# Two-layer decoder trunk: differential attention, retention, MLPs and gated embeddings

A Trainium2 kernel in Tile, and a series of changes to it. Each change is traced through the code, then its result is given.

The kernel runs 512 tokens of width 1024 through an attention layer and a retention layer, each followed by a squared-ReLU MLP and a gated per-layer embedding. The fp32 operands of the main products are split into a high and a low `F32R` part, and `mm3` sums three matmuls into a PSUM bank; the 8 banks are shared as 3 `mm`, 2 `s`, 2 `tr` and 1 `av`. `Weights` streams 128 x 1024 blocks through 3 raw and 5 split buffers, four blocks ahead of use, with its loads kept in program order on the sync queue. In the attention layer a sorted `plan` of positions interleaves projections, transposes, scores, value products and norms; elsewhere the code order is direct. Semaphores are generated from tile accesses, and slots of each tag are handed out at first writes in code order.

## The inputs

The reference program's inputs, by name, type and shape:

~~~text
x: float32 [1, 512, 1024]
p: float32 [2, 1, 512, 256]
norm_mix: float32 [2, 1024]
norm_mlp: float32 [2, 1024]
norm_pe: float32 [2, 1024]
a_w_qkv: float32 [1, 1024, 3072]
a_w_o: float32 [1, 1024, 1024]
a_g_q: float32 [1, 64]
a_g_k: float32 [1, 64]
a_lam_q1: float32 [1, 64]
a_lam_k1: float32 [1, 64]
a_lam_q2: float32 [1, 64]
a_lam_k2: float32 [1, 64]
a_g_sub: float32 [1, 128]
r_w_in: float32 [1, 1024, 6144]
r_w_out: float32 [1, 2048, 1024]
r_g_gn: float32 [1, 512]
mlp_w1: float32 [2, 1024, 4096]
mlp_w2: float32 [2, 4096, 1024]
pe_w_up: float32 [2, 256, 1024]
pe_w_gate: float32 [2, 1024, 1024]
~~~

## The kernel

This version passes the check below.

~~~python
import math
from contextlib import ExitStack
import numpy as np
import concourse.bass as bass
import concourse.tile as tile
from concourse import mybir
from concourse._compat import with_exitstack
F32 = mybir.dt.float32
F32R = mybir.dt.float32r
AF = mybir.ActivationFunctionType
ALU = mybir.AluOpType
AX = mybir.AxisListType
P = 128
T = 512
NT = T // P
D = 1024
KD = D // P
FF = 4096
PLE = 256
AH = 8
DH = 64
RH = 4
RDK = 256
RDV = 512
EPS = 1e-6
LAM_INIT = 0.8 - 0.6 * math.exp(-0.3 * 0)
MASK = 1e38
C_MIX, C_MLP, C_PE = 0, 16, 32
C_GQ, C_GK, C_GSUB, C_GGN, C_LAM = 48, 49, 50, 51, 55
N_SMALL = C_LAM + 256
RAW_BUFS, W_BUFS, SLOTS = 3, 5, 30
L_SCALE = 4
L_TURN = 6
L_S = 11
L_T = (23, 21, 21, 19)
L_HEAD = (16, 14, 16, 3)
L_KT = (3, 3, 3, 3)
L_AV = (4.5, 6.5, 5, 4)
L_N = 4
class Weights:
    def __init__(self, tc, pool, order, ahead):
        self.tc, self.nc, self.pool, self.order, self.ahead = tc, tc.nc, pool, order, ahead
        self.made = []
        self.at = 0
        self.lo_engines = (self.nc.vector,)
        self.parts = 1
        self.by_dma = False
    def load(self):
        nc = self.nc
        i = len(self.made)
        src = self.order[i]
        raw = self.pool.tile([P, 1024], F32, name=f"raw{i}", tag="raw", bufs=RAW_BUFS)
        hi = self.pool.tile([P, 1024], F32R, name=f"wh{i}", tag="wh", bufs=W_BUFS)
        lo = self.pool.tile([P, 1024], F32R, name=f"wl{i}", tag="wl", bufs=W_BUFS)
        if self.by_dma:
            self.tc.keep_in_program_order(nc.sync.dma_start(out=raw, in_=src))
            nc.scalar.copy(out=hi, in_=raw)
            nc.scalar.activation(out=lo, in_=raw, func=AF.Copy, scale=-1.0)
            nc.gpsimd.dma_start(out=lo, in_=raw, accum_op=ALU.add)
            self.made.append((hi, lo))
            return
        n = 1024 // self.parts
        for c in range(self.parts):
            s = slice(c * n, c * n + n)
            self.tc.keep_in_program_order(nc.sync.dma_start(out=raw[:, s], in_=src[:, s]))
            nc.scalar.copy(out=hi[:, s], in_=raw[:, s])
            m = n // len(self.lo_engines)
            for j, e in enumerate(self.lo_engines):
                r = slice(c * n + j * m, c * n + j * m + m)
                e.tensor_tensor(out=lo[:, r], in0=raw[:, r], in1=hi[:, r].bitcast(F32), op=ALU.subtract)
        self.made.append((hi, lo))
    def next(self):
        i = self.at
        self.at += 1
        while len(self.made) < min(i + 1 + self.ahead, len(self.order)):
            self.load()
        pair = self.made[i]
        self.made[i] = None
        return pair
@with_exitstack
def decoder_trunk(ctx: ExitStack, tc, xT, pT, small, dist, decay, ident,
                  w_v, w_qk, w_o, w_up0, w1_0, w2_0, w_g0,
                  w_rv, w_rqk, w_rg, w_ro, w_up1, w1_1, w2_1, w_g1, out):
    nc = tc.nc
    gp = ctx.enter_context(tc.tile_pool(name="gp", bufs=1))
    pp = ctx.enter_context(tc.tile_pool(name="pp", bufs=1, space=bass.MemoryType.PSUM))
    def psum(tag, bufs, name):
        return pp.tile([P, T], F32, name=name, tag=tag, bufs=bufs)
    def ps_mm(name):
        return psum("mm", 3, name)
    def ps_s(name):
        return psum("s", 2, name)
    def ps_tr(name):
        return psum("tr", 2, name)
    def ps_av(name):
        return psum("av", 1, name)
    def load(out, in_):
        tc.keep_in_program_order(nc.sync.dma_start(out=out, in_=in_))
    def slot(name, dt=F32):
        return gp.tile([P, T], dt, name=name, tag="slot", bufs=SLOTS)
    def gate_order(up, g):
        return [up[0], up[1]] + [g[i] for i in range(8)]
    order = []
    order += [w_v[i] for i in range(4)]
    order += [w_qk[i] for i in range(8)]
    order += [w_v[i] for i in range(4, 8)]
    order += [w_qk[i] for i in range(8, 16)]
    order += [w_o[i] for i in range(6)] + [w_up0[0], w_o[6], w_o[7], w_up0[1]]
    for c in range(4):
        order += [w1_0[8 * c + i] for i in range(8)]
        order += [w2_0[8 * c + i] for i in range(8)]
    order += [w_g0[i] for i in range(8)]
    for h in range(RH):
        order += [w_rv[4 * h + i] for i in range(4)]
        if h > 0:
            order += [w_ro[4 * h - 4 + i] for i in range(4)]
        order += [w_rqk[4 * h + i] for i in range(4)]
        order += [w_rg[4 * h + i] for i in range(4)]
    order += [w_up1[0], w_up1[1]]
    order += [w_ro[4 * RH - 4 + i] for i in range(4)]
    for c in range(4):
        order += [w1_1[8 * c + i] for i in range(8)]
        order += [w2_1[8 * c + i] for i in range(8)]
    order += [w_g1[i] for i in range(8)]
    W = Weights(tc, gp, order, W_BUFS - 1)
    def split_into(hi, lo, src, scale=None, lo_engine=None):
        e = lo_engine or nc.vector
        if scale is None:
            nc.scalar.copy(out=hi, in_=src)
            e.tensor_tensor(out=lo, in0=src, in1=hi.bitcast(F32), op=ALU.subtract)
        else:
            nc.scalar.activation(out=hi, in_=src, func=AF.Copy, scale=scale)
            nc.vector.scalar_tensor_tensor(
                out=lo, in0=src, scalar=scale, in1=hi.bitcast(F32), op0=ALU.mult, op1=ALU.subtract
            )
    def hilo(pool, name, src, shape=(P, T), tag=None, bufs=None, scale=None):
        tag = tag or name
        hi = pool.tile(list(shape), F32R, name=name + "h", tag=tag + "h", bufs=bufs)
        lo = pool.tile(list(shape), F32R, name=name + "l", tag=tag + "l", bufs=bufs)
        split_into(hi, lo, src, scale)
        return hi, lo
    def slots(name, src, scale=None, lo_engine=None):
        hi = slot(name + "h", F32R)
        lo = slot(name + "l", F32R)
        split_into(hi, lo, src, scale, lo_engine)
        return hi, lo
    def mm3(ps, a, b, start, stop):
        nc.tensor.matmul(ps, a[0], b[0], start=start, stop=False)
        nc.tensor.matmul(ps, a[0], b[1], start=False, stop=False)
        nc.tensor.matmul(ps, a[1], b[0], start=False, stop=stop)
    def cols(pair, *ix):
        return tuple(t[(slice(None), *ix)] for t in pair)
    def block(pair, k):
        return tuple(t.rearrange("p (a n) -> p a n", a=2)[:, k % 2, :] for t in pair)
    def token(pair, tt):
        return cols(pair, slice(tt * P, tt * P + P))
    def tiles(n, begin, unit, end, late=None, late_at=2):
        i = 0
        if late is not None:
            st = [begin(0), begin(1)]
            for j in range(2):
                for k in range(KD - 1):
                    if (j, k) == (1, late_at):
                        late[0]()
                    unit(st[j], j, k)
            for j in range(2):
                unit(st[j], j, KD - 1)
            late[1]()
            for j in range(2):
                end(st[j], j)
            i = 2
        for j in range(i, n):
            s = begin(j)
            for k in range(KD):
                unit(s, j, k)
            end(s, j)
    def make_z(src, gain_col, k, make=slot):
        zh = make(f"zh{gain_col}_{k}", F32R)
        zl = make(f"zl{gain_col}_{k}", F32R)
        split_into(zh, zl, src, sm[:, gain_col + k : gain_col + k + 1])
        return zh, zl
    def squares(acc, src, k, engine=None):
        if k == 0:
            tc.keep_in_program_order(nc.scalar.activation(out=acc, in_=src, func=AF.Square))
        else:
            sq = slot("sq")
            nc.scalar.activation(out=sq, in_=src, func=AF.Square)
            (engine or nc.gpsimd).tensor_tensor(out=acc, in0=acc, in1=sq, op=ALU.add)
    def inverse_rms(rs, ps, n):
        nc.scalar.activation(out=rs, in_=ps, func=AF.Sqrt, bias=eps, scale=1.0 / n)
        nc.vector.reciprocal(out=rs, in_=rs)
    def column_sums(ps, pair):
        nc.tensor.matmul(ps, ones_r, pair[0], start=True, stop=False)
        nc.tensor.matmul(ps, ones_r, pair[1], start=False, stop=True)
    def rs_rows(acc, name):
        rs = slot(name)
        st = {}
        def first():
            st["ps"] = ps_av(name + "p")
            column_sums(st["ps"], slots(name + "s", acc))
        def second():
            inverse_rms(rs, st["ps"], D)
        return (first, second), rs
    def rst_columns(acc, rst, name):
        ps = ps_tr(name)
        for tt in range(NT):
            nc.tensor.matmul(ps[:, tt : tt + 1], acc[:, tt * P : tt * P + P], ones[:, 0:1], start=True, stop=True)
        nc.vector.tensor_scalar(
            out=rst, in0=ps[:, 0:NT], scalar1=1.0 / D, scalar2=EPS, op0=ALU.mult, op1=ALU.add
        )
        nc.gpsimd.tensor_tensor(out=rst, in0=rst, in1=mhalf[:, 0:NT], op=ALU.pow)
    sm = gp.tile([P, N_SMALL], F32, name="sm")
    load(sm, small)
    eps = gp.tile([P, 1], F32, name="eps")
    nc.vector.memset(eps, EPS)
    ones = gp.tile([P, P], F32, name="ones")
    nc.vector.memset(ones, 1.0)
    ones_r = gp.tile([P, P], F32R, name="ones_r")
    nc.scalar.copy(out=ones_r, in_=ones)
    mhalf = gp.tile([P, 8], F32, name="mhalf")
    nc.vector.memset(mhalf, -0.5)
    warm = ps_tr("warm")
    for i in range(9):
        nc.tensor.matmul(warm[:, 0:P], ones, ones, start=True, stop=True)
    acc = slot("acc_a")
    z = []
    W.parts = 2
    for k in range(KD):
        t = slot(f"xin{k}")
        load(t, xT[k])
        z.append(make_z(t, C_MIX, k))
        if k % 2 == 0:
            W.load()
            W.parts = 1
        squares(acc, t, k)
    def up_unit(pu, wu, p, m):
        for j in range(2):
            o = (m % 4) * 256 + j * P
            mm3(pu, cols(wu[m // 4], slice(o, o + P)), p[j], j == 0, j == 1)
    dp = ctx.enter_context(tc.tile_pool(name="dp", bufs=1, space=bass.MemoryType.DRAM))
    up0 = dp.tile([KD // 2, P, 2, T], F32, name="up0")
    with tc.tile_pool(name="at", bufs=1) as ap:
        rst = ap.tile([P, NT], F32, name="rst")
        v = {}
        def put_v(ps, b, tt):
            for j in range(2):
                v[2 * b + j, tt] = hilo(
                    ap, f"v{b}{tt}{j}", ps[:, j * 256 : j * 256 + 256], shape=(P, 256), tag="v", bufs=10,
                    scale=rst[:, tt : tt + 1],
                )
        pv = [ps_mm(f"pv{tt}") if tt < 3 else ps_av(f"pv{tt}") for tt in range(NT)]
        for k in range(KD):
            if k % 2 == 0:
                w = W.next()
            for tt in range(NT):
                mm3(pv[tt], token(z[k], tt), block(w, k), k == 0, k == KD - 1)
        rst_columns(acc, rst, "prst0")
        W.by_dma = True
        idn = ap.tile([P, P], F32, name="idn")
        load(idn, ident)
        dst = ap.tile([P, T], F32, name="dst")
        load(dst, dist)
        tc.keep_in_program_order(nc.scalar.preload_act_table_set("natural_log_exp_and_others"))
        lp = ap.tile([P, 2, DH], F32, name="lp")
        lamv = sm[:, C_LAM : C_LAM + 256].rearrange("p (a b d) -> p a b d", a=2, b=2)
        nc.vector.tensor_tensor(out=lp, in0=lamv[:, :, 0, :], in1=lamv[:, :, 1, :], op=ALU.mult)
        ls = ap.tile([P, 2], F32, name="ls")
        nc.vector.tensor_reduce(out=ls, in_=lp, axis=AX.X, op=ALU.add)
        nc.scalar.activation(out=ls, in_=ls, func=AF.Exp)
        nlam = ap.tile([P, 1], F32, name="nlam")
        nc.vector.tensor_tensor(out=nlam, in0=ls[:, 1:2], in1=ls[:, 0:1], op=ALU.subtract)
        nc.vector.tensor_scalar(out=nlam, in0=nlam, scalar1=-LAM_INIT, scalar2=None, op0=ALU.add)
        gq = ap.tile([P, 1], F32, name="gq")
        nc.vector.tensor_scalar(out=gq, in0=sm[:, C_GQ : C_GQ + 1], scalar1=-(DH ** -0.5), scalar2=None, op0=ALU.mult)
        gk = sm[:, C_GK : C_GK + 1]
        gs = ap.tile([P, 1], F32, name="gs")
        nc.vector.tensor_scalar(out=gs, in0=sm[:, C_GSUB : C_GSUB + 1], scalar1=1.0 - LAM_INIT, scalar2=None, op0=ALU.mult)
        for tt in range(NT):
            put_v(pv[tt], 0, tt)
        qkt, res, eT, po, oT = {}, {}, {}, {}, {}
        aT, bias, mn, su = {}, {}, {}, {}
        def norm_qk(ps, g, tt):
            sq = slot("qks")
            nc.scalar.activation(out=sq, in_=ps, func=AF.Square, scale=rst[:, tt : tt + 1])
            t = slot("qkt")
            nc.scalar.activation(out=t, in_=ps, func=AF.Copy, scale=rst[:, tt : tt + 1])
            r = ap.tile([P, 8], F32, name="qkr", tag="qkr", bufs=3)
            nc.vector.tensor_reduce(out=r, in_=sq.rearrange("p (a d) -> p a d", a=8), axis=AX.X, op=ALU.add)
            nc.vector.tensor_scalar(out=r, in0=r, scalar1=1.0 / DH, scalar2=EPS, op0=ALU.mult, op1=ALU.add)
            y = ap.tile([P, 8], F32, name="qky", tag="qky", bufs=3)
            nc.scalar.activation(out=y, in_=r, func=AF.Ln)
            nc.scalar.activation(out=y, in_=y, func=AF.Exp, scale=-0.5)
            u = ap.tile([P, 8], F32, name="qku", tag="qku", bufs=3)
            nc.vector.tensor_tensor(out=u, in0=y, in1=y, op=ALU.mult)
            nc.vector.tensor_tensor(out=u, in0=u, in1=r, op=ALU.mult)
            nc.vector.tensor_scalar(out=u, in0=u, scalar1=-1.0, scalar2=-0.5, op0=ALU.add, op1=ALU.mult)
            nc.vector.tensor_tensor(out=u, in0=u, in1=y, op=ALU.mult)
            nc.vector.tensor_tensor(out=r, in0=u, in1=y, op=ALU.add)
            qkt[g, tt] = t, r
        def scale_qk(g, tt):
            t, r = qkt[g, tt]
            a = t.rearrange("p (a d) -> p a d", a=8)
            (
                nc.vector.tensor_tensor(
                    out=a, in0=a, in1=r.rearrange("p (a o) -> p a o", o=1).broadcast_to([P, 8, DH]), op=ALU.mult
                )
            )
        def turn_qk(g, tt):
            if tt == 0:
                for what in "qk":
                    for part in "hl":
                        res[g, what, part] = ap.tile(
                            [P, 2, T], F32R, name=f"{what}{part}{g}", tag=f"{what}{part}", bufs=2
                        )
            tf = qkt.pop((g, tt))[0]
            pt = ps_tr(f"ptqk{g}{tt}")
            for j in range(4):
                nc.tensor.transpose(pt[:, j * P : j * P + P], tf[:, j * P : j * P + P], idn)
            for n, (what, gain) in enumerate((("q", gq), ("k", gk))):
                split_into(
                    res[g, what, "h"][:, :, tt * P : tt * P + P],
                    res[g, what, "l"][:, :, tt * P : tt * P + P],
                    pt[:, 2 * n * P : 2 * n * P + 2 * P].rearrange("p (a n) -> p a n", a=2),
                    gain,
                )
        emptied = []
        def scores(g, i):
            n = P * (i + 1)
            joint = n <= T // 2
            pss = [ps_s(f"ps{g}{i}{c}") for c in range(2)] if joint else None
            made = []
            for j in range(2):
                h = 2 * g + j
                q = (res[g, "q", "h"][:, j, :], res[g, "q", "l"][:, j, :])
                k = (res[g, "k", "h"][:, j, :], res[g, "k", "l"][:, j, :])
                s = [pss[c][:, j * (T // 2) : j * (T // 2) + n] if joint else ps_s(f"ps{h}{i}{c}")[:, 0:n] for c in range(2)]
                for m in range(3):
                    for c in (0, 1) if m == 2 else (1, 0):
                        rows = slice(DH * c, DH * c + DH)
                        a = q[1 if m == 1 else 0][rows, i * P : i * P + P]
                        b = k[1 if m == 0 else 0][rows, 0:n]
                        p = nc.tensor.matmul(s[c], a, b, start=m == 0, stop=m == 2)
                        if (j if joint else 0, m, c) != (0, 0, 1):
                            tc.keep_in_program_order(p)
                        else:
                            for done in emptied:
                                tc.add_manual_dep(
                                    p.ins, done.ins.name,
                                    mybir.DependencyInfo(mybir.DependencyClass.Sync, mybir.DependencyReason.DATA),
                                    reason="the pair of banks",
                                )
                            emptied.clear()
                if joint:
                    made.append((h, s))
                else:
                    weigh(h, i, s)
            for h, s in made:
                weigh(h, i, s)
        def weigh(h, i, pss):
            if i == 0:
                bias[h] = ap.tile([P, T], F32, name="bias", tag="bias", bufs=2)
                nc.gpsimd.tensor_scalar(
                    out=bias[h], in0=dst, scalar1=2.0 ** (-8.0 * (h + 1) / AH), scalar2=0.0, op0=ALU.mult, op1=ALU.add
                )
                mn[h] = ap.tile([P, NT, 2], F32, name="mn", tag="mn", bufs=3)
                su[h] = ap.tile([P, NT, 2], F32, name="su", tag="su", bufs=3)
            n = P * (i + 1)
            es = (ap.tile([P, n], F32, name=f"e{i}", tag=f"e{i}", bufs=4), slot("es")[:, 0:n])
            for c in range(2):
                emptied.append(nc.vector.tensor_tensor_reduce(
                    out=es[c], in0=pss[c], in1=bias[h][:, T - n : T], op0=ALU.add, op1=ALU.min,
                    scale=1.0, scalar=3e38, accum_out=mn[h][:, i, c : c + 1],
                ))
                nc.scalar.activation(
                    out=es[c], in_=es[c], func=AF.Exp, scale=-1.0, bias=mn[h][:, i, c : c + 1],
                    accum_out=su[h][:, i, c : c + 1],
                )
            nc.vector.reciprocal(out=su[h][:, i, :], in_=su[h][:, i, :])
            nc.vector.tensor_scalar(
                out=es[1], in0=es[1], scalar1=su[h][:, i, 1:2], scalar2=nlam, op0=ALU.mult, op1=ALU.mult
            )
            nc.vector.scalar_tensor_tensor(
                out=es[0], in0=es[0], scalar=su[h][:, i, 0:1], in1=es[1], op0=ALU.mult, op1=ALU.add
            )
            eT[h, i] = es[0]
        def turn_a(h, kt):
            n = T - kt * P
            pt = ps_tr(f"pt{h}{kt}")
            for i in range(kt, NT):
                nc.tensor.transpose(pt[:, (i - kt) * P : (i - kt + 1) * P], eT[h, i][:, kt * P : kt * P + P], idn)
            aT[h, kt] = hilo(ap, f"aT{kt}", pt[:, 0:n], shape=(P, n), bufs=1 if kt < 2 else 2)
        def values(h, kt):
            if kt == 0:
                po[h] = ps_s(f"po{h}") if h == AH - 1 else ps_av(f"po{h}")
            j = h % 2
            mm3(
                po[h][:, kt * P : T], cols(v[h // 2, kt], slice(j * P, j * P + P)), aT.pop((h, kt)),
                kt == 0, kt == NT - 1,
            )
            if kt == NT - 1:
                sq = slot("osq")
                nc.scalar.activation(out=sq, in_=po[h], func=AF.Square)
                po[h] = po[h], sq, slots(f"osq{h}", sq, lo_engine=nc.gpsimd)
        def sub_norm(h):
            ps, sq, pair = po.pop(h)
            pn = ps_tr(f"pn{h}")
            column_sums(pn, pair)
            nc.scalar.activation(out=sq, in_=pn, func=AF.Ln, bias=eps, scale=1.0 / P)
            nc.scalar.activation(out=sq, in_=sq, func=AF.Exp, scale=-0.5)
            u = slot("osu")
            nc.scalar.activation(out=u, in_=sq, func=AF.Square)
            nc.vector.scalar_tensor_tensor(out=u, in0=pn, scalar=P * EPS, in1=u, op0=ALU.add, op1=ALU.mult)
            nc.gpsimd.tensor_scalar(out=u, in0=u, scalar1=-0.5 / P, scalar2=1.5, op0=ALU.mult, op1=ALU.add)
            nc.vector.scalar_tensor_tensor(out=sq, in0=ps, scalar=gs, in1=sq, op0=ALU.mult, op1=ALU.mult)
            nc.vector.tensor_tensor(out=sq, in0=sq, in1=u, op=ALU.mult)
            oT[h] = slots(f"oT{h}", sq)
        plan = []
        def place(pos, fn, *args):
            plan.append((pos, len(plan), fn, args))
        cur = {}
        def token_unit(what, b, tt, k):
            if tt == 0 and k == 0:
                cur["blk"] = [W.next() for _ in range(4)]
            if k == 0:
                cur[tt] = (ps_s if (what, b) == ("qk", 0) and tt < 2 else ps_mm)(f"p{what}{b}{tt}")
            mm3(cur[tt], token(z[k], tt), block(cur["blk"][k // 2], k), k == 0, k == KD - 1)
            if k == KD - 1:
                (put_v if what == "v" else norm_qk)(cur[tt], b, tt)
        pos = 0
        qk_at = {}
        for what, b in (("qk", 0), ("qk", 1), ("v", 1), ("qk", 2), ("qk", 3)):
            if what == "qk":
                qk_at[b] = pos
            for tt in range(NT):
                for k in range(KD):
                    p = tt * KD + k if tt < 2 else 2 * KD + 4 * (k // 2) + 2 * (tt % 2) + k % 2
                    place(pos + p, token_unit, what, b, tt, k)
            pos += NT * KD
        x, zn = [], []
        st = {"w": {}, "ps": {}}
        groups = ((0, 4), (4, 2), (6, 2))
        def out_unit(g, m, j):
            first, n = groups[g]
            per = 8 // n
            if (g, m // per) not in st["w"]:
                st["w"][g, m // per] = W.next()
            if j == 0:
                st["ps"][m] = (ps_s if (g, m) == (2, 3) else ps_mm)(f"po{g}{m}_")
            o = ((m % per) * n + j) * P
            ps = st["ps"][m]
            mm3(ps, cols(st["w"][g, m // per], slice(o, o + P)), oT[first + j], j == 0, j == n - 1)
            if j == n - 1:
                if g == 0:
                    t = slot(f"x{m}")
                    load(t, xT[m])
                    x.append(t)
                nc.vector.tensor_tensor(out=x[m], in0=x[m], in1=ps, op=ALU.add)
                if g == 2:
                    if m == 0:
                        st["acc"] = slot("acc_0")
                    zn.append(make_z(x[m], C_MLP, m))
                    squares(st["acc"], x[m], m, nc.vector)
        pus = {}
        def past(name, tag, dt):
            return ap.tile([P, 2, T], dt, name=name, tag=tag, bufs=2)
        def early_up(m):
            if m == 0:
                p32 = past("p32", "qh", F32)
                load(p32, pT[0])
                ph, pl = past("p0h", "ql", F32R), past("p0l", "kl", F32R)
                split_into(ph, pl, p32)
                pus["p"] = [cols((ph, pl), j) for j in range(2)]
                pus["w"] = []
            if m % 4 == 0:
                pus["w"].append(W.next())
            pu = (ps_tr if m % 2 == 0 else ps_s)(f"pu0{m}")
            up_unit(pu, pus["w"], pus["p"], m)
            if m % 2 == 0:
                pus["t"] = past(f"pus{m}", ("kh", "kh", "qh", "ql")[m // 2], F32)
            nc.scalar.copy(out=pus["t"][:, m % 2, :], in_=pu)
            if m % 2 == 1:
                nc.scalar.dma_start(out=up0[m // 2], in_=pus["t"])
        units = [(out_unit, (g, m, j)) for g in range(2) for m in range(KD) for j in range(groups[g][1])]
        units += [(early_up, (m,)) for m in range(0, 2)]
        units += [(out_unit, (2, m, j)) for j in range(2) for m in range(4)]
        units += [(early_up, (m,)) for m in range(2, 4)]
        units += [(out_unit, (2, m, j)) for m in range(4, KD) for j in range(2)]
        units += [(early_up, (m,)) for m in range(4, KD)]
        for fn, u in units:
            place(pos, fn, *u)
            pos += 1
        for g in range(4):
            s = qk_at[g]
            for tt in range(NT):
                e = s + (7, 15, 30, 34)[tt]
                place(e + L_SCALE, scale_qk, g, tt)
                place(e + L_TURN, turn_qk, g, tt)
                place(e + L_S, scores, g, tt)
            t0 = s + NT * KD - 1 + L_T[g]
            for j in range(2):
                for kt in range(NT):
                    tp = t0 + L_HEAD[g] * j + L_KT[g] * kt
                    place(tp, turn_a, 2 * g + j, kt)
                    place(tp + L_AV[g], values, 2 * g + j, kt)
                place(tp + L_AV[g] + L_N, sub_norm, 2 * g + j)
        for _, _, fn, args in sorted(plan, key=lambda s: s[:2]):
            fn(*args)
        z, acc = zn, st["acc"]
    def embedding(pl, layer):
        p32 = pl.tile([P, 2, T], F32, name=f"p32_{layer}", tag="p32")
        load(p32, pT[layer])
        return [hilo(pl, f"p{layer}{j}", p32[:, j, :], tag=f"p{j}") for j in range(2)]
    def mlp(z, acc, layer, late_at=2):
        late, rs = rs_rows(acc, f"rsm{layer}")
        nacc = None
        zn = []
        with tc.tile_pool(name=f"mlp{layer}", bufs=1) as mp:
            for c in range(4):
                hs = []
                def begin(f):
                    if (layer, c, f) == (0, 0, 4):
                        W.by_dma = False
                    return W.next(), ps_mm(f"ph{layer}{c}{f}")
                def unit(s, f, k):
                    mm3(s[1], cols(s[0], slice(k * P, k * P + P)), z[k], k == 0, k == KD - 1)
                def end(s, f):
                    t = mp.tile([P, T], F32, name="ht", tag="ht", bufs=3)
                    nc.vector.scalar_tensor_tensor(out=t, in0=s[1], scalar=0.0, in1=rs, op0=ALU.max, op1=ALU.mult)
                    nc.scalar.activation(out=t, in_=t, func=AF.Square)
                    hs.append(hilo(mp, "h", t, bufs=10))
                tiles(8, begin, unit, end, late if c == 0 else None, late_at)
                for m in range(KD):
                    w = W.next()
                    ps = ps_mm(f"py{layer}{c}{m}")
                    for f in range(8):
                        mm3(ps, cols(w, slice(f * P, f * P + P)), hs[f], f == 0, f == 7)
                    nc.vector.tensor_tensor(out=x[m], in0=x[m], in1=ps, op=ALU.add)
                    if c == 3:
                        if m == 0:
                            nacc = slot(f"acc_p{layer}")
                        zn.append(make_z(x[m], C_PE + 8 * layer, m))
                        squares(nacc, x[m], m)
        return zn, nacc
    def gated_embedding(z, acc, p, layer, last, make=slot, made=None):
        late, rs = rs_rows(acc, f"rsp{layer}")
        st = {"acc": None}
        zn = []
        with tc.tile_pool(name=f"gate{layer}", bufs=1) as ap:
            wu = [W.next() for _ in range(2)] if made is None else None
            def begin(m):
                if made is None:
                    pu = ps_tr(f"pu{layer}{m}")
                    up_unit(pu, wu, p, m)
                else:
                    pu = made(ap, m)
                return W.next(), ps_mm(f"pg{layer}{m}") if whole(m) else None, pu
            def whole(m):
                return not last or m < KD - 1
            def unit(s, m, k):
                if whole(m):
                    mm3(s[1], cols(s[0], slice(k * P, k * P + P)), z[k], k == 0, k == KD - 1)
            def end(s, m):
                w, pg, pu = s
                n = T if whole(m) else T // 2
                for c in range(0, T, n):
                    r = slice(c, c + n)
                    if not whole(m):
                        pg = ps_mm(f"pg{layer}{m}{c}")
                        for k in range(KD):
                            mm3(pg[:, r], cols(w, slice(k * P, k * P + P)), cols(z[k], r), k == 0, k == KD - 1)
                    t = ap.tile([P, T], F32, name="gt", tag="gt", bufs=3)
                    nc.vector.tensor_tensor(out=t[:, r], in0=pg[:, r], in1=rs[:, r], op=ALU.mult)
                    nc.scalar.activation(out=t[:, r], in_=t[:, r], func=AF.Sigmoid)
                    nc.vector.tensor_tensor(out=t[:, r], in0=pu[:, r], in1=t[:, r], op=ALU.mult)
                    nc.vector.tensor_tensor(out=x[m][:, r], in0=x[m][:, r], in1=t[:, r], op=ALU.add)
                    if last:
                        nc.sync.dma_start(out=out[m][:, r], in_=x[m][:, r])
                if not last:
                    if m == 0:
                        st["acc"] = slot(f"acc_m{layer}")
                    zn.append(make_z(x[m], C_MIX + 8, m, make))
                    squares(st["acc"], x[m], m)
            tiles(KD, begin, unit, end, late)
        return zn, st["acc"]
    with tc.tile_pool(name="zp", bufs=1) as zp:
        def zslot(name, dt):
            return zp.tile([P, T], dt, name=name, tag="z", bufs=16)
        def back(pool, m):
            t = pool.tile([P, T], F32, name="put", tag="put", bufs=4)
            load(t, up0[m // 2][:, m % 2, :])
            return t
        z, acc = mlp(z, acc, 0)
        z, acc = gated_embedding(z, acc, None, 0, False, zslot, made=back)
        late, rs = rs_rows(acc, "rsr")
        zn = []
        with tc.tile_pool(name="ret", bufs=1) as ap:
            rst = ap.tile([P, NT], F32, name="rst1")
            def late_first():
                rst_columns(acc, rst, "prst1")
                late[0]()
            def project(h, go):
                last = h == RH - 1
                pss, ws = {}, {}
                def out_unit(m, j):
                    if m % 2 == 0 and j == 0:
                        ws[m // 2] = W.next()
                    if j == 0:
                        pss[m] = ps_s(f"rx{h}{m}") if last and m in (3, 4) else ps_mm(f"rx{h}{m}")
                    o = (m % 2) * 512 + j * P
                    mm3(pss[m], cols(ws[m // 2], slice(o, o + P)), go[j], j == 0, j == 3)
                    if j == 3:
                        nc.vector.tensor_tensor(out=x[m], in0=x[m], in1=pss[m], op=ALU.add)
                        if last:
                            if m == 0:
                                pss["acc"] = slot("acc_1")
                            zn.append(make_z(x[m], C_MLP + 8, m))
                            squares(pss["acc"], x[m], m)
                if last:
                    for j in range(4):
                        for m in range(4):
                            out_unit(m, j)
                for m in range(4 if last else 0, KD):
                    for j in range(4):
                        out_unit(m, j)
                return pss.get("acc")
            go_before = None
            for h in range(RH):
                dec = ap.tile([P, T], F32, name="dec", tag="dec", bufs=2)
                load(dec, decay[h])
                blk = [W.next() for _ in range(4)]
                v = []
                def begin(tt):
                    return ps_mm(f"rv{h}{tt}")
                def unit(ps, tt, k):
                    mm3(ps, token(z[k], tt), block(blk[k // 2], k), k == 0, k == KD - 1)
                def end(ps, tt):
                    v.append(hilo(ap, "rv", ps, bufs=5, scale=rst[:, tt : tt + 1]))
                tiles(NT, begin, unit, end, (late_first, late[1]) if h == 0 else None, late_at=5)
                if h > 0:
                    project(h - 1, go_before)
                if h == RH - 1:
                    p1 = embedding(ap, 1)
                qk = []
                for n in range(4):
                    w = W.next()
                    ps = ps_mm(f"rqk{h}{n}")
                    for k in range(KD):
                        mm3(ps, cols(w, slice(k * P, k * P + P)), z[k], k == 0, k == KD - 1)
                    t = ap.tile([P, T], F32, name="rt", tag="rt", bufs=4)
                    nc.vector.tensor_tensor(out=t, in0=ps, in1=rs, op=ALU.mult)
                    qk.append(slots("rqk", t))
                ts = []
                gate = {}
                def gate_units(et, first, last):
                    if first == 0:
                        gate[et] = W.next(), ps_mm(f"rg{h}{et}")
                    w, ps = gate[et]
                    for k in range(first, last):
                        mm3(ps, cols(w, slice(k * P, k * P + P)), z[k], k == 0, k == KD - 1)
                    if last == KD:
                        t = ap.tile([P, T], F32, name="rt", tag="rt", bufs=4)
                        nc.vector.tensor_tensor(out=t, in0=ps, in1=rs, op=ALU.mult)
                        nc.scalar.activation(out=t, in_=t, func=AF.Silu)
                        ts.append(t)
                gate_units(0, 0, 4)
                sc = []
                for jt in range(NT):
                    n = T - jt * P
                    ps = ps_s(f"rs{h}{jt}")
                    for dt in range(2):
                        mm3(
                            ps[:, 0:n], cols(qk[2 + dt], slice(jt * P, jt * P + P)), cols(qk[dt], slice(jt * P, T)),
                            dt == 0, dt == 1,
                        )
                    t = ap.tile([P, T], F32, name="rt", tag="rt", bufs=4)
                    nc.vector.tensor_tensor(out=t[:, 0:n], in0=ps[:, 0:n], in1=dec[:, 0:n], op=ALU.mult)
                    sc.append(hilo(ap, f"sc{jt}", t[:, 0:n], shape=(P, n), bufs=1))
                gate_units(0, 4, KD)
                os_ = []
                oacc = slot("oacc")
                for et in range(4):
                    ps = ps_tr(f"ro{h}{et}")
                    for jt in range(NT):
                        mm3(ps[:, jt * P : T], cols(v[jt], slice(et * P, et * P + P)), sc[jt], jt == 0, jt == NT - 1)
                    o = slot("ro")
                    nc.scalar.copy(out=o, in_=ps)
                    squares(oacc, ps, et)
                    os_.append(o)
                ohl = slots("oacc", oacc)
                go = []
                ro = slot("ror")
                def gated(et):
                    o = os_[et]
                    nc.vector.scalar_tensor_tensor(
                        out=o, in0=o, scalar=sm[:, C_GGN + et : C_GGN + et + 1], in1=ro, op0=ALU.mult, op1=ALU.mult
                    )
                    nc.gpsimd.tensor_tensor(out=o, in0=o, in1=ts[et], op=ALU.mult)
                    go.append(slots("go", o))
                gate_units(1, 0, KD)
                gate_units(2, 0, 2)
                pn = ps_av(f"rn{h}")
                column_sums(pn, ohl)
                inverse_rms(ro, pn, RDV)
                gate_units(2, 2, KD)
                gated(0)
                gated(1)
                gate_units(3, 0, KD)
                gated(2)
                gated(3)
                go_before = go
            wu = [W.next() for _ in range(2)]
            made = []
            for m in range(KD):
                pu = (ps_tr if m % 2 == 0 else ps_s)(f"pu1{m}")
                up_unit(pu, wu, p1, m)
                t = zslot(f"pus{m}", F32)
                nc.scalar.copy(out=t, in_=pu)
                made.append(t)
            acc = project(RH - 1, go_before)
            z = zn
        z, acc = mlp(z, acc, 1, late_at=5)
        gated_embedding(z, acc, None, 1, True, made=lambda pool, m: made[m])
def _moving(w):
    n = w.shape[1] // 512
    return w.reshape(4, 2, P, n, 512).transpose(3, 0, 2, 1, 4).reshape(4 * n, P, 1024)
def _still(w, m):
    k = w.shape[0] // P
    n = w.shape[1] // P
    return w.reshape(k, P, n // m, m, P).transpose(2, 1, 3, 0, 4).reshape(n // m, P, m * k * P)
def _layout(a):
    a = {k: np.asarray(v) for k, v in a.items()}
    f = {}
    x = a["x"][0]
    f["xT"] = x.T.reshape(KD, P, T)
    f["pT"] = a["p"][:, 0].transpose(0, 2, 1).reshape(2, 2, P, T).transpose(0, 2, 1, 3)
    def col(v):
        return v.reshape(-1, P).T
    lam = np.concatenate([a[n][0] for n in ("a_lam_q1", "a_lam_k1", "a_lam_q2", "a_lam_k2")])
    f["small"] = np.concatenate(
        [col(a["norm_mix"]), col(a["norm_mlp"]), col(a["norm_pe"]), col(np.tile(a["a_g_q"][0], 2)),
         col(np.tile(a["a_g_k"][0], 2)), col(a["a_g_sub"][0]), col(a["r_g_gn"][0]),
         np.broadcast_to(lam, (P, 256))], axis=1)
    rel = np.arange(P)[:, None] - (np.arange(T)[None, :] - (T - P))
    f["dist"] = np.where(rel >= 0, rel, MASK).astype(np.float32)
    gamma = 1.0 - 2.0 ** (-5.0 - np.arange(RH))
    fwd = np.arange(T)[None, :] - np.arange(P)[:, None]
    f["decay"] = np.where(
        fwd >= 0, np.exp(np.maximum(fwd, 0)[None] * np.log(gamma)[:, None, None]) * RDK ** -0.5, 0.0
    ).astype(np.float32)
    f["ident"] = np.eye(P, dtype=np.float32)
    wq = a["a_w_qkv"][0]
    f["w_v"] = _moving(wq[:, 2 * D :])
    f["w_qk"] = _moving(
        np.concatenate([wq[:, o + 256 * g : o + 256 * g + 256] for g in range(4) for o in (0, D)], axis=1))
    f["w_o"] = np.concatenate(
        [_still(a["a_w_o"][0][P * h : P * h + P * n], 8 // n) for h, n in ((0, 4), (4, 2), (6, 2))])
    for i in range(2):
        f[f"w_up{i}"] = _still(a["pe_w_up"][i], 4)
        w1, w2 = a["mlp_w1"][i], a["mlp_w2"][i]
        f[f"w1_{i}"] = _still(w1, 1)
        f[f"w2_{i}"] = np.concatenate([_still(w2[1024 * c : 1024 * c + 1024], 1) for c in range(4)])
        f[f"w_g{i}"] = _still(a["pe_w_gate"][i], 1)
    wr = a["r_w_in"][0]
    f["w_rv"] = _moving(wr[:, 2 * D : 4 * D])
    f["w_rqk"] = np.concatenate(
        [_still(wr[:, o + RDK * h : o + RDK * h + RDK], 1) for h in range(RH) for o in (0, D)])
    f["w_rg"] = _still(wr[:, 4 * D :], 1)
    f["w_ro"] = np.concatenate([_still(a["r_w_out"][0][512 * h : 512 * h + 512], 2) for h in range(RH)])
    return f
_ORDER = ["xT", "pT", "small", "dist", "decay", "ident", "w_v", "w_qk", "w_o", "w_up0", "w1_0", "w2_0", "w_g0",
          "w_rv", "w_rqk", "w_rg", "w_ro", "w_up1", "w1_1", "w2_1", "w_g1"]
def kernel(**inputs):
    import concourse.bacc as bacc
    from concourse.bass_utils import run_bass_kernel_spmd
    nc = bacc.Bacc("TRN2", target_bir_lowering=False, num_devices=1)
    laid = _layout(inputs)
    arrays, args = {}, []
    for name in _ORDER:
        a = np.ascontiguousarray(laid[name])
        arrays[f"in_{name}"] = a
        args.append(nc.dram_tensor(f"in_{name}", a.shape, mybir.dt.from_np(a.dtype), kind="ExternalInput").ap())
    out = nc.dram_tensor("out_xT", (KD, P, T), F32, kind="ExternalOutput").ap()
    with tile.TileContext(nc) as tc:
        decoder_trunk(tc, *args, out)
    r = run_bass_kernel_spmd(nc, [arrays], core_ids=[0])
    got = r.results[0]["out_xT"]
    return np.ascontiguousarray(got.reshape(D, T).T).reshape(1, T, D)
~~~

## The check

Each version is built for the chip and then run in the instruction-level simulator with its race detector on. The run must end, and the outputs must be finite and agree with the reference within bounds. A version can fail by a data race (a PSUM bank conflict among them), a semaphore race, a deadlock, NaN or inf, wrong values, a read of memory that it has not written, or a refusal by the build. The simulator fills memory that was never written with NaN and refuses most reads of bytes that still belong to an earlier tile. Tile gives a tile its slot at its first write; tiles of one tag take their slots in the order in which the code first writes them, while other ready work may be reordered; a deadlock over slots is found when the kernel is built.

## Change 1, to the kernel above

~~~diff
--- before.py
+++ after.py
@@ -201,14 +201,15 @@
         def second():
             inverse_rms(rs, st["ps"], D)
         return (first, second), rs
-    def rst_columns(acc, rst, name):
+    def rst_columns(acc, rst, name, ms=None):
         ps = ps_tr(name)
         for tt in range(NT):
             nc.tensor.matmul(ps[:, tt : tt + 1], acc[:, tt * P : tt * P + P], ones[:, 0:1], start=True, stop=True)
+        ms = ms or rst
         nc.vector.tensor_scalar(
-            out=rst, in0=ps[:, 0:NT], scalar1=1.0 / D, scalar2=EPS, op0=ALU.mult, op1=ALU.add
+            out=ms, in0=ps[:, 0:NT], scalar1=1.0 / D, scalar2=EPS, op0=ALU.mult, op1=ALU.add
         )
-        nc.gpsimd.tensor_tensor(out=rst, in0=rst, in1=mhalf[:, 0:NT], op=ALU.pow)
+        nc.gpsimd.tensor_tensor(out=rst, in0=ms, in1=mhalf[:, 0:NT], op=ALU.pow)
     sm = gp.tile([P, N_SMALL], F32, name="sm")
     load(sm, small)
     eps = gp.tile([P, 1], F32, name="eps")
@@ -254,7 +255,9 @@
                 w = W.next()
             for tt in range(NT):
                 mm3(pv[tt], token(z[k], tt), block(w, k), k == 0, k == KD - 1)
-        rst_columns(acc, rst, "prst0")
+        epsq = ap.tile([P, NT], F32, name="epsq")
+        rst_columns(acc, rst, "prst0", epsq)
+        nc.vector.tensor_scalar(out=epsq, in0=epsq, scalar1=EPS, scalar2=None, op0=ALU.mult)
         W.by_dma = True
         idn = ap.tile([P, P], F32, name="idn")
         load(idn, ident)
@@ -274,37 +277,35 @@
         nc.vector.tensor_scalar(out=gq, in0=sm[:, C_GQ : C_GQ + 1], scalar1=-(DH ** -0.5), scalar2=None, op0=ALU.mult)
         gk = sm[:, C_GK : C_GK + 1]
         gs = ap.tile([P, 1], F32, name="gs")
-        nc.vector.tensor_scalar(out=gs, in0=sm[:, C_GSUB : C_GSUB + 1], scalar1=1.0 - LAM_INIT, scalar2=None, op0=ALU.mult)
+        nc.vector.tensor_scalar(out=gs, in0=sm[:, C_GSUB : C_GSUB + 1], scalar1=-(1.0 - LAM_INIT) / (2.0 * P), scalar2=None, op0=ALU.mult)
         for tt in range(NT):
             put_v(pv[tt], 0, tt)
         qkt, res, eT, po, oT = {}, {}, {}, {}, {}
         aT, bias, mn, su = {}, {}, {}, {}
         def norm_qk(ps, g, tt):
             sq = slot("qks")
-            nc.scalar.activation(out=sq, in_=ps, func=AF.Square, scale=rst[:, tt : tt + 1])
-            t = slot("qkt")
-            nc.scalar.activation(out=t, in_=ps, func=AF.Copy, scale=rst[:, tt : tt + 1])
+            nc.scalar.activation(out=sq, in_=ps, func=AF.Square)
             r = ap.tile([P, 8], F32, name="qkr", tag="qkr", bufs=3)
             nc.vector.tensor_reduce(out=r, in_=sq.rearrange("p (a d) -> p a d", a=8), axis=AX.X, op=ALU.add)
-            nc.vector.tensor_scalar(out=r, in0=r, scalar1=1.0 / DH, scalar2=EPS, op0=ALU.mult, op1=ALU.add)
+            nc.vector.tensor_scalar(
+                out=r, in0=r, scalar1=1.0 / DH, scalar2=epsq[:, tt : tt + 1], op0=ALU.mult, op1=ALU.add
+            )
             y = ap.tile([P, 8], F32, name="qky", tag="qky", bufs=3)
             nc.scalar.activation(out=y, in_=r, func=AF.Ln)
             nc.scalar.activation(out=y, in_=y, func=AF.Exp, scale=-0.5)
             u = ap.tile([P, 8], F32, name="qku", tag="qku", bufs=3)
-            nc.vector.tensor_tensor(out=u, in0=y, in1=y, op=ALU.mult)
-            nc.vector.tensor_tensor(out=u, in0=u, in1=r, op=ALU.mult)
-            nc.vector.tensor_scalar(out=u, in0=u, scalar1=-1.0, scalar2=-0.5, op0=ALU.add, op1=ALU.mult)
-            nc.vector.tensor_tensor(out=u, in0=u, in1=y, op=ALU.mult)
-            nc.vector.tensor_tensor(out=r, in0=u, in1=y, op=ALU.add)
+            nc.vector.tensor_tensor(out=u, in0=y, in1=r, op=ALU.mult)
+            nc.vector.scalar_tensor_tensor(out=u, in0=u, scalar=-0.5, in1=y, op0=ALU.mult, op1=ALU.mult)
+            nc.vector.scalar_tensor_tensor(out=r, in0=u, scalar=1.5, in1=y, op0=ALU.add, op1=ALU.mult)
+            qkt[g, tt] = ps, r
+        def scale_qk(g, tt):
+            ps, r = qkt[g, tt]
+            t = slot("qkt")
+            nc.vector.tensor_tensor(
+                out=t.rearrange("p (a d) -> p a d", a=8), in0=ps.rearrange("p (a d) -> p a d", a=8),
+                in1=r.rearrange("p (a o) -> p a o", o=1).broadcast_to([P, 8, DH]), op=ALU.mult,
+            )
             qkt[g, tt] = t, r
-        def scale_qk(g, tt):
-            t, r = qkt[g, tt]
-            a = t.rearrange("p (a d) -> p a d", a=8)
-            (
-                nc.vector.tensor_tensor(
-                    out=a, in0=a, in1=r.rearrange("p (a o) -> p a o", o=1).broadcast_to([P, 8, DH]), op=ALU.mult
-                )
-            )
         def turn_qk(g, tt):
             if tt == 0:
                 for what in "qk":
@@ -410,9 +411,8 @@
             u = slot("osu")
             nc.scalar.activation(out=u, in_=sq, func=AF.Square)
             nc.vector.scalar_tensor_tensor(out=u, in0=pn, scalar=P * EPS, in1=u, op0=ALU.add, op1=ALU.mult)
-            nc.gpsimd.tensor_scalar(out=u, in0=u, scalar1=-0.5 / P, scalar2=1.5, op0=ALU.mult, op1=ALU.add)
-            nc.vector.scalar_tensor_tensor(out=sq, in0=ps, scalar=gs, in1=sq, op0=ALU.mult, op1=ALU.mult)
-            nc.vector.tensor_tensor(out=sq, in0=sq, in1=u, op=ALU.mult)
+            nc.vector.scalar_tensor_tensor(out=u, in0=u, scalar=-3.0 * P, in1=sq, op0=ALU.add, op1=ALU.mult)
+            nc.vector.scalar_tensor_tensor(out=sq, in0=ps, scalar=gs, in1=u, op0=ALU.mult, op1=ALU.mult)
             oT[h] = slots(f"oT{h}", sq)
         plan = []
         def place(pos, fn, *args):
~~~

The change moves the `rst` scaling out of `norm_qk` by way of `epsq`, lets `scale_qk` read the projection from PSUM, and regroups the Newton steps there and in `sub_norm`. Two things are to be checked: whether each `ps` kept for `scale_qk` frees its bank without waiting on work that needs that bank or a later `slot` tile, and whether the regrouped factors, with `epsq` and `gs`, equal the old products.

`qkt[g, tt] = ps, r` now keeps each projection bank until `scale_qk`. Tag `s` has 2 banks, taken in the first `qk` block by token tiles 0 and 1. Their `scale_qk` calls stand at 7 + 4 = 11 and 15 + 4 = 19, while `scores(0, 0)` stands at 7 + 11 = 18 and wants two `ps_s` tiles. Its first matmul, `c` = 1, takes the bank freed at 11. The next, `c` = 0, needs token tile 1's bank, which `scale_qk(0, 1)` has still to read.

That call writes `slot("qkt")`, which in tag `slot` comes after the two `slot("es")` tiles of `weigh`. The first `es` needs the `c` = 1 scores, and their `m` = 1 matmul is kept by `keep_in_program_order` behind the blocked `c` = 0 matmul. The bank waits for `qkt`, `qkt` for `es`, and `es` for the bank.

The factors agree: `epsq` is EPS / rst², so the new `r` carries `rst` once, and the -2P in `u` cancels the -1/(2P) in `gs`. The circle stops the build before any value exists.

Verdict: it deadlocks.

Result: the version deadlocked.

~~~text
DeadlockException: Deadlock detected!
Tile bias_874 (needed by I-875, InstTensorScalarPtr from kernel.py::363) is waiting for a slot of tag 'bias' (without tag= or offset=, a tile's tag is its name) of pool 'at' (bufs=2); all of that tag's slots are held by bias_510, bias_523.
Tile ps000_496 (needed by I-499, InstMatmult from kernel.py::343) is waiting for a slot of tag 's' of pool 'pp' (bufs=2); all of that tag's slots are held by pqk01_433, ps001_497.
Tile wh13_650 (needed by I-653, InstTensorCopy from kernel.py::57) is waiting for a slot of tag 'wh' of pool 'gp' (bufs=5); all of that tag's slots are held by wh10_383, wh11_390, wh12_643, wh8_369, wh9_376.
[cut]
~~~

## Change 2, to the kernel above

~~~diff
--- before.py
+++ after.py
@@ -582,15 +582,26 @@
                     squares(st["acc"], x[m], m)
             tiles(KD, begin, unit, end, late)
         return zn, st["acc"]
+    z, acc = mlp(z, acc, 0)
+    def back(up):
+        def made(pool, m):
+            t = pool.tile([P, T], F32, name="put", tag="put", bufs=4)
+            load(t, up[m // 2][:, m % 2, :])
+            return t
+        return made
+    def back_at_once(up):
+        ts = []
+        def made(pool, m):
+            if m == 0:
+                for i in range(KD):
+                    ts.append(pool.tile([P, T], F32, name=f"put{i}"))
+                    load(ts[i], up[i // 2][:, i % 2, :])
+            return ts[m]
+        return made
     with tc.tile_pool(name="zp", bufs=1) as zp:
         def zslot(name, dt):
             return zp.tile([P, T], dt, name=name, tag="z", bufs=16)
-        def back(pool, m):
-            t = pool.tile([P, T], F32, name="put", tag="put", bufs=4)
-            load(t, up0[m // 2][:, m % 2, :])
-            return t
-        z, acc = mlp(z, acc, 0)
-        z, acc = gated_embedding(z, acc, None, 0, False, zslot, made=back)
+        z, acc = gated_embedding(z, acc, None, 0, False, zslot, made=back(up0))
         late, rs = rs_rows(acc, "rsr")
         zn = []
         with tc.tile_pool(name="ret", bufs=1) as ap:
~~~

The change runs the first `mlp` before the pool `zp` is opened, makes `back` a factory taking `up0`, and defines `back_at_once` without calling it. Two things are to be checked: whether tiles of `zp` and `gate0` that take over bytes of `mlp0` are written only after its last readers, and whether the `put` loads, held in program order with the weight loads, wait on nothing that needs later loads.

Pool `mlp0` has 23 tiles of 2,048 bytes per partition: 3 `ht`, 10 `hh`, 10 `hl`. `zp` needs 16 and `gate0` 7, and both now open after `mlp0` closes. The first `z` write is `make_z` in `end(s, 0)`. It reads `x[0]` after the gate product, so it follows `pg`, which needs `z[0]` to `z[7]`, made from `x[0]` to `x[7]` after all eight `py` groups of chunk 3 read `hs`. Each `x[m]` takes the sums of the four chunks in turn, so all reads of `hs` are over. `gt` is written from the same `pg`. `put` has no such data path, but it receives bytes only when the `mlp0` tile that held them is released by its last accessor.

When the last `w2_0` block is fetched, `next` has already loaded `w_g0[0]` to `w_g0[3]`. The first `put` load comes after these, so every weight that `mlp0` needs is ahead of it; `w_g0[4]`, behind it, serves only the gate. In code order at most 2 of the 4 `put` buffers are live, since `end(st[j], j)` reads both before `begin(2)`. `back_at_once` is never called and makes no tile.

Verdict: it passes the check.

Result: the version passed the check.

## Change 3, to the kernel above

~~~diff
--- before.py
+++ after.py
@@ -201,14 +201,15 @@
         def second():
             inverse_rms(rs, st["ps"], D)
         return (first, second), rs
-    def rst_columns(acc, rst, name):
+    def rst_columns(acc, rst, name, ms=None):
         ps = ps_tr(name)
         for tt in range(NT):
             nc.tensor.matmul(ps[:, tt : tt + 1], acc[:, tt * P : tt * P + P], ones[:, 0:1], start=True, stop=True)
+        ms = ms or rst
         nc.vector.tensor_scalar(
-            out=rst, in0=ps[:, 0:NT], scalar1=1.0 / D, scalar2=EPS, op0=ALU.mult, op1=ALU.add
+            out=ms, in0=ps[:, 0:NT], scalar1=1.0 / D, scalar2=EPS, op0=ALU.mult, op1=ALU.add
         )
-        nc.gpsimd.tensor_tensor(out=rst, in0=rst, in1=mhalf[:, 0:NT], op=ALU.pow)
+        nc.gpsimd.tensor_tensor(out=rst, in0=ms, in1=mhalf[:, 0:NT], op=ALU.pow)
     sm = gp.tile([P, N_SMALL], F32, name="sm")
     load(sm, small)
     eps = gp.tile([P, 1], F32, name="eps")
@@ -254,7 +255,9 @@
                 w = W.next()
             for tt in range(NT):
                 mm3(pv[tt], token(z[k], tt), block(w, k), k == 0, k == KD - 1)
-        rst_columns(acc, rst, "prst0")
+        epsq = ap.tile([P, NT], F32, name="epsq")
+        rst_columns(acc, rst, "prst0", epsq)
+        nc.vector.tensor_scalar(out=epsq, in0=epsq, scalar1=EPS, scalar2=None, op0=ALU.mult)
         W.by_dma = True
         idn = ap.tile([P, P], F32, name="idn")
         load(idn, ident)
@@ -274,37 +277,35 @@
         nc.vector.tensor_scalar(out=gq, in0=sm[:, C_GQ : C_GQ + 1], scalar1=-(DH ** -0.5), scalar2=None, op0=ALU.mult)
         gk = sm[:, C_GK : C_GK + 1]
         gs = ap.tile([P, 1], F32, name="gs")
-        nc.vector.tensor_scalar(out=gs, in0=sm[:, C_GSUB : C_GSUB + 1], scalar1=1.0 - LAM_INIT, scalar2=None, op0=ALU.mult)
+        nc.vector.tensor_scalar(out=gs, in0=sm[:, C_GSUB : C_GSUB + 1], scalar1=-(1.0 - LAM_INIT) / (2.0 * P), scalar2=None, op0=ALU.mult)
         for tt in range(NT):
             put_v(pv[tt], 0, tt)
         qkt, res, eT, po, oT = {}, {}, {}, {}, {}
         aT, bias, mn, su = {}, {}, {}, {}
         def norm_qk(ps, g, tt):
             sq = slot("qks")
-            nc.scalar.activation(out=sq, in_=ps, func=AF.Square, scale=rst[:, tt : tt + 1])
-            t = slot("qkt")
-            nc.scalar.activation(out=t, in_=ps, func=AF.Copy, scale=rst[:, tt : tt + 1])
+            nc.scalar.activation(out=sq, in_=ps, func=AF.Square)
             r = ap.tile([P, 8], F32, name="qkr", tag="qkr", bufs=3)
             nc.vector.tensor_reduce(out=r, in_=sq.rearrange("p (a d) -> p a d", a=8), axis=AX.X, op=ALU.add)
-            nc.vector.tensor_scalar(out=r, in0=r, scalar1=1.0 / DH, scalar2=EPS, op0=ALU.mult, op1=ALU.add)
+            nc.vector.tensor_scalar(
+                out=r, in0=r, scalar1=1.0 / DH, scalar2=epsq[:, tt : tt + 1], op0=ALU.mult, op1=ALU.add
+            )
             y = ap.tile([P, 8], F32, name="qky", tag="qky", bufs=3)
             nc.scalar.activation(out=y, in_=r, func=AF.Ln)
             nc.scalar.activation(out=y, in_=y, func=AF.Exp, scale=-0.5)
             u = ap.tile([P, 8], F32, name="qku", tag="qku", bufs=3)
-            nc.vector.tensor_tensor(out=u, in0=y, in1=y, op=ALU.mult)
-            nc.vector.tensor_tensor(out=u, in0=u, in1=r, op=ALU.mult)
-            nc.vector.tensor_scalar(out=u, in0=u, scalar1=-1.0, scalar2=-0.5, op0=ALU.add, op1=ALU.mult)
-            nc.vector.tensor_tensor(out=u, in0=u, in1=y, op=ALU.mult)
-            nc.vector.tensor_tensor(out=r, in0=u, in1=y, op=ALU.add)
+            nc.vector.tensor_tensor(out=u, in0=y, in1=r, op=ALU.mult)
+            nc.vector.scalar_tensor_tensor(out=u, in0=u, scalar=-0.5, in1=y, op0=ALU.mult, op1=ALU.mult)
+            nc.vector.scalar_tensor_tensor(out=r, in0=u, scalar=1.5, in1=y, op0=ALU.add, op1=ALU.mult)
+            qkt[g, tt] = ps, r
+        def scale_qk(g, tt):
+            ps, r = qkt[g, tt]
+            t = slot("qkt")
+            nc.vector.tensor_tensor(
+                out=t.rearrange("p (a d) -> p a d", a=8), in0=ps.rearrange("p (a d) -> p a d", a=8),
+                in1=r.rearrange("p (a o) -> p a o", o=1).broadcast_to([P, 8, DH]), op=ALU.mult,
+            )
             qkt[g, tt] = t, r
-        def scale_qk(g, tt):
-            t, r = qkt[g, tt]
-            a = t.rearrange("p (a d) -> p a d", a=8)
-            (
-                nc.vector.tensor_tensor(
-                    out=a, in0=a, in1=r.rearrange("p (a o) -> p a o", o=1).broadcast_to([P, 8, DH]), op=ALU.mult
-                )
-            )
         def turn_qk(g, tt):
             if tt == 0:
                 for what in "qk":
@@ -410,9 +411,8 @@
             u = slot("osu")
             nc.scalar.activation(out=u, in_=sq, func=AF.Square)
             nc.vector.scalar_tensor_tensor(out=u, in0=pn, scalar=P * EPS, in1=u, op0=ALU.add, op1=ALU.mult)
-            nc.gpsimd.tensor_scalar(out=u, in0=u, scalar1=-0.5 / P, scalar2=1.5, op0=ALU.mult, op1=ALU.add)
-            nc.vector.scalar_tensor_tensor(out=sq, in0=ps, scalar=gs, in1=sq, op0=ALU.mult, op1=ALU.mult)
-            nc.vector.tensor_tensor(out=sq, in0=sq, in1=u, op=ALU.mult)
+            nc.vector.scalar_tensor_tensor(out=u, in0=u, scalar=-3.0 * P, in1=sq, op0=ALU.add, op1=ALU.mult)
+            nc.vector.scalar_tensor_tensor(out=sq, in0=ps, scalar=gs, in1=u, op0=ALU.mult, op1=ALU.mult)
             oT[h] = slots(f"oT{h}", sq)
         plan = []
         def place(pos, fn, *args):
@@ -422,7 +422,7 @@
             if tt == 0 and k == 0:
                 cur["blk"] = [W.next() for _ in range(4)]
             if k == 0:
-                cur[tt] = (ps_s if (what, b) == ("qk", 0) and tt < 2 else ps_mm)(f"p{what}{b}{tt}")
+                cur[tt] = ((ps_s, ps_av)[tt] if (what, b) == ("qk", 0) and tt < 2 else ps_mm)(f"p{what}{b}{tt}")
             mm3(cur[tt], token(z[k], tt), block(cur["blk"][k // 2], k), k == 0, k == KD - 1)
             if k == KD - 1:
                 (put_v if what == "v" else norm_qk)(cur[tt], b, tt)
~~~

The change lets `scale_qk` read the raw projection from PSUM, with `epsq` carrying the token norm, regroups the Newton steps, and gives the second token tile of the first `qk` block to `ps_av`. Two things are to be checked: whether every bank held until `scale_qk` is released before `scores` or `values` must have it, and whether the new forms of `r`, `gs` and `u` equal the old ones.

In the first `qk` block token tile 0 is in tag `s` and is last read by `scale_qk` at 11; the second `s` bank is unused, so `scores(0, 0)` at 18 finds two. Tile 1 is in `av`, after `put_v` has emptied `pv[3]`; it is read at 19, and the first `values` stands at 54 + 4.5 = 58.5. Tiles 2 and 3 are in `mm`, read at 34 and 38. The next block claims `mm` banks at 32 (the third, free), 40, 48 and 50, after reads at 34, 38 and 43. The last block's reads at 147, 162 and 166 precede `out_unit` claims at 160, 164 and 168. In code order each claim has a bank, so the earliest unfinished instruction can run. `qkt` now starts later than in `norm_qk`, so tag `slot` holds no more tiles.

`epsq` is EPS times (the token mean square plus EPS), that is EPS / rst². Hence `r` is the old one over rst², `y` gains `rst`, and `(1.5 - 0.5*y*y*r)*y` carries it once onto raw `ps`. In `sub_norm`, `(u - 3P)*sq` is -2P times the old Newton product, and `gs` holds -1/(2P).

Verdict: it passes the check.

Result: the version passed the check.

## Change 4, on top of change 3

~~~diff
--- before.py
+++ after.py
@@ -284,12 +284,12 @@
         aT, bias, mn, su = {}, {}, {}, {}
         def norm_qk(ps, g, tt):
             sq = slot("qks")
-            nc.scalar.activation(out=sq, in_=ps, func=AF.Square)
+            nc.scalar.activation(out=sq, in_=ps, func=AF.Square, scale=rst[:, tt : tt + 1])
+            t = slot("qkt")
+            nc.scalar.activation(out=t, in_=ps, func=AF.Copy, scale=rst[:, tt : tt + 1])
             r = ap.tile([P, 8], F32, name="qkr", tag="qkr", bufs=3)
             nc.vector.tensor_reduce(out=r, in_=sq.rearrange("p (a d) -> p a d", a=8), axis=AX.X, op=ALU.add)
-            nc.vector.tensor_scalar(
-                out=r, in0=r, scalar1=1.0 / DH, scalar2=epsq[:, tt : tt + 1], op0=ALU.mult, op1=ALU.add
-            )
+            nc.vector.tensor_scalar(out=r, in0=r, scalar1=1.0 / DH, scalar2=EPS, op0=ALU.mult, op1=ALU.add)
             y = ap.tile([P, 8], F32, name="qky", tag="qky", bufs=3)
             nc.scalar.activation(out=y, in_=r, func=AF.Ln)
             nc.scalar.activation(out=y, in_=y, func=AF.Exp, scale=-0.5)
~~~

The change makes `norm_qk` scale its square by `rst` and add plain `EPS` again, and writes a scaled copy `t` in a `slot` tile, while `scale_qk` stays as it was. Two things are to be checked: whether the product of `ps` and `r` in `scale_qk` carries the token factor `rst` exactly once, and whether the added `qkt` tile takes and releases its slot without blocking later `slot` tiles.

`norm_qk` now squares `rst * ps`, takes the mean over 64 and adds `EPS`, so after the Newton step `r` is 1 / sqrt(rst² · mean(ps²) + EPS). That factor belongs to a projection already multiplied by `rst`. The scaled copy is `t`, but the function still ends with `qkt[g, tt] = ps, r`, and `scale_qk` multiplies the raw `ps` by `r`. The result is the wanted row divided by `rst`. In the version it starts from, `epsq` put `rst` into `r`; here nothing does.

The added `t = slot("qkt")` is written once and never read. Its only accessor is the copy, so its slot comes back right after it, and `scale_qk` takes a tile of its own. No later `slot` tile is blocked, and the build goes through.

`turn_qk` passes the rows on, so the logit of tokens i and j is off by 1 / (rst_i · rst_j). `_layout` takes `xT` from `x` without normalising it, so nothing makes `rst` 1. The distance bias is added unscaled and `AF.Exp` is not scale-free, so the attention weights, and with them `out`, are wrong.

Verdict: it gives wrong values.

Result: the version gave wrong values.

~~~text
output 0 (1, 512, 1024): relative error 3.954e-01 (under 2e-2 is asked for); farthest at (0, 246, 354): -40.87997817993164 for 80.67667388916016
~~~
